# A change to a kernel

A Trainium2 kernel in raw Bass. Each change is traced through the code before it is run; then its result is given, and at the end why.

## The inputs

From the reference program:

~~~python
D_MODEL = 1024
BATCH = 1
SEQ = 512
DEPTH = 1
DEC_BATCH = 8
DEC_SEQ = 1
PAST_LEN = 1024
PAGE_SIZE = 128
MIX_WIDTH = D_MODEL
RWKV_WIDTH = MIX_WIDTH // 2
RWKV_HEAD = 64
RWKV_HEADS = RWKV_WIDTH // RWKV_HEAD
W_LORA = 64
A_LORA = 64
G_LORA = 128
RWKV_COLS = 3 * RWKV_WIDTH + W_LORA + A_LORA + G_LORA
SWA_WIDTH = MIX_WIDTH - RWKV_WIDTH
SWA_HEAD = 64
SWA_HEADS = SWA_WIDTH // SWA_HEAD
SWA_KV_HEADS = 2
KV_WIDTH = SWA_KV_HEADS * SWA_HEAD
SWA_COLS = SWA_WIDTH + 2 * KV_WIDTH
IN_COLS = RWKV_COLS + SWA_COLS
WINDOW = 128
BLOCK = 128
ROPE_THETA = 10000.0
MEM_TOKENS = 256
X_HEADS = 4
X_HEAD = 128
X_WIDTH = X_HEADS * X_HEAD
N_GROUPS = 4
EXPERTS_PER_GROUP = 8
TOP_K = 2
EXPERT_HIDDEN = 128
NORM_EPS = 1e-5
GN_EPS = 64e-5
L2_EPS = 1e-12
kernel_name = 'hymba_rwkv7_swa_sink_hmoe_step'
F32 = jnp.float32
~~~

The reference program's inputs, by name, type and shape:

~~~text
x_prompt: float32 [1, 512, 1024]
x_sample: float32 [8, 1, 1024]
mem_prompt: float32 [1, 256, 1024]
state_rwkv_shift: float32 [1, 8, 1792]
state_rwkv_wkv: float32 [1, 8, 8, 64, 64]
cache_swa_k: float32 [1, 8, 128, 2, 64]
cache_swa_v: float32 [1, 8, 128, 2, 64]
cache_mem_k: float32 [1, 8, 256, 4, 128]
cache_mem_v: float32 [1, 8, 256, 4, 128]
norm_mix: float32 [1, 1024]
w_in: float32 [1, 1024, 2560]
mu_shift: float32 [1, 1792]
w_decay0: float32 [1, 512]
w_decay_up: float32 [1, 64, 512]
a0: float32 [1, 512]
w_a_up: float32 [1, 64, 512]
w_g_up: float32 [1, 128, 512]
k_k: float32 [1, 512]
k_a: float32 [1, 512]
r_k: float32 [1, 8, 64]
ln_x_w: float32 [1, 512]
ln_x_b: float32 [1, 512]
attn_sink: float32 [1, 8]
w_out: float32 [1, 1024, 1024]
norm_cross: float32 [1, 1024]
norm_mem: float32 [1, 1024]
w_cq: float32 [1, 1024, 512]
w_ck: float32 [1, 1024, 512]
w_cv: float32 [1, 1024, 512]
w_co: float32 [1, 512, 1024]
norm_ffn: float32 [1, 1024]
w_group_router: float32 [1, 1024, 4]
b_group_router: float32 [1, 4]
w_expert_router: float32 [1, 1024, 32]
b_expert_router: float32 [1, 32]
w_exp_gate: float32 [1, 4, 8, 1024, 128]
w_exp_up: float32 [1, 4, 8, 1024, 128]
w_exp_down: float32 [1, 4, 8, 128, 1024]
norm_final: float32 [1024]
~~~

## The kernel

This version passes the check below. Parts that the changes do not touch are left out, as marked.

~~~python
from contextlib import ExitStack
import numpy as np
import concourse.bass as bass
from concourse import mybir
F32 = mybir.dt.float32
I32 = mybir.dt.int32
U32 = mybir.dt.uint32
ALU = mybir.AluOpType
ACT = mybir.ActivationFunctionType
X = mybir.AxisListType.X
P = 128
D = 1024
KD = D // P
SEQ = 512
NS = 8
NT = SEQ + NS
HALF = NT // 2
TILES = SEQ // P
# ... lines 19 to 23 left out
RW = 14
# ... lines 25 to 31 left out
KAPPA = float(np.exp(-0.5))
NEG = -1e30
NE = 32
FH = 128
PAIRS_E = 2 * NT
BS = 64
# ... lines 38 to 44 stand in the diff
FRONT_ORDER = [("proj", 12), ("proj", 13), ("proj", 14), ("lora_in", 0), ("proj", 15), ("mT", 0), ("lora", 0), ("mem", 0),
               ("proj", 4), ("proj", 5), ("proj", 6), ("proj", 7), ("proj", 0), ("pre", 0), ("proj", 1), ("pre", 1),
               ("sums", 0), ("post", 0), ("proj", 2), ("sums", 1), ("pre", 2), ("post", 1), ("proj", 3), ("proj", 8),
               ("sums", 2), ("pre", 3), ("post", 2), ("proj", 9), ("proj", 10), ("sums", 3), ("post", 3),
               ("proj", 11), ("proj", 16), ("proj", 17), ("proj", 18), ("proj", 19)]
RECUR_ORDER = [("tok", 0, 0), ("AB", 0, 0), ("AB", 0, 1), ("N0", 0, 0), ("level", 0, 0), ("level", 0, 1),
               ("sample", 0, 0)] + [("level", 0, k) for k in range(2, 6)] + [("fin", 0, 0)]
for _t in range(1, TILES):
    RECUR_ORDER += [("tok", _t, 0), ("U", _t - 1, 0)] + [("sample", 0, 1)] * (_t == 1) + \
# ... lines 54 to 67 left out
def tile_rows(t):
    return P if t < TILES else NS
def bank_plan():
# ... lines 71 to 87 left out
    for what, t, n in RECUR_ORDER:
# ... lines 89 to 96 left out
        else:
            g += {"tok": [(("tok", t, i), "a") for i in range(3)],
# ... lines 99 to 107 left out
                  "vk": [(("vtok",), "a"), (("kvout",), "a")],
# ... lines 109 to 135 left out
def small_kernel(nc, A, O):
    plan = bank_plan()
    place = {key: n for n, (key, _) in enumerate(plan)}
    rank, count = {}, {"v": 0, "a": 0}
    for key, e in plan:
        count[e] += 1
        rank[key] = (e, count[e])
# ... lines 143 to 149 stand in the diff
                start = at["_end"]
                at["_end"] = start + words
            at[name] = start
            return arena[:, start:start + words]
        at["_end"] = 0
# ... lines 155 to 158 left out
        tri = region("tri", P)
        sel = region("sel", 5 * P).rearrange("p (a t) -> p a t", a=5)
        cosT = region("cosT", NT)
        sinT = region("sinT", NT)
        misc = region("misc", MISC)
# ... lines 164 to 174 left out
        shiftS = region("shiftS", RW * NS).rearrange("p (j n) -> p j n", j=RW)
        PC = region("PC", 32).rearrange("p (c n) -> p c n", c=4)
        wS = region("wS", 32).rearrange("p (c n) -> p c n", c=4)
        hA = region("hA", KD * NT).rearrange("p (k n) -> p k n", k=KD)
        hB = region("hB", KD * NT).rearrange("p (k n) -> p k n", k=KD)
        ring = [region(f"ring{i}", 4096) for i in range(3)]
        PR = region("PR", RW * (NT + 1)).rearrange("p (j n) -> p j n", j=RW)
        SQ = region("SQ", SW * NT).rearrange("p (j n) -> p j n", j=SW)
        B0 = region("B0", 4 * NT).rearrange("p (c n) -> p c n", c=4)
        B1 = region("B1", 4 * NT).rearrange("p (c n) -> p c n", c=4)
        xreg = region("x", 5 * D)
        x = xreg.rearrange("p (t n) -> p t n", t=5)
# ... lines 187 to 193 stand in the diff
        junk = arena[:, at["B0"]:at["B0"] + D]
        prow = arena[:, at["B0"] + 1100:at["B0"] + 1100 + P]
        srow = arena[:, at["B1"]:at["B1"] + RCOLS]
        sg = arena[:, at["x"]:at["x"] + 2080].rearrange("p (c n) -> p c n", c=4)
        aa = arena[:, at["x"] + 2080:at["x"] + 4160].rearrange("p (c n) -> p c n", c=4)
        reset = arena[:, at["x"] + 4160:at["x"] + 4160 + SEQ]
        tmp = [arena[:, at["x"] + 4672 + i * NT:at["x"] + 4672 + (i + 1) * NT] for i in range(9)]
        assert at["x"] + 4672 + 9 * NT <= at["_end"] and at["tokV"] == at["x"] + 5 * D
# ... lines 202 to 204 left out
        Xi = arena[:, at["x"]:at["x"] + 1024].rearrange("p (h t) -> p h t", h=H)
        Mi = [arena[:, at["x"] + 1024 * (1 + i):at["x"] + 1024 * (2 + i)].rearrange("p (h t) -> p h t", h=H)
              for i in range(2)]
        Ni = [arena[:, at["x"] + 1024 * (3 + i):at["x"] + 1024 * (4 + i)].rearrange("p (h t) -> p h t", h=H)
# ... lines 209 to 217 left out
        SS = arena[:, at["hB"] + 2080:at["hB"] + 2080 + 2048].rearrange("p (i j) -> p i j", i=32)
# ... lines 219 to 223 left out
        svt6 = ring[0][0:NS, 0:3072].rearrange("p (a n) -> p a n", a=6)
        ysr = ring[1][0:NS, 512:1024]
        shiftO = arena[0:9, at["tokV"]:at["tokV"] + RCOLS]
        wkvO = ring[1][0:64, 0:512]
        RK = [hA.rearrange("p k n -> p (k n)")[:, i * NT:(i + 1) * NT] for i in range(2)]
        hAf = arena[:, at["hA"]:at["hA"] + KD * NT]
        vtok = hAf[:, 1040:1552].rearrange("p (t n) -> p t n", t=4)
        PTa = hAf[:, 1552:3600].rearrange("p (h a q) -> p h a q", h=H, a=2)
        PTc = arena[:, at["tokV"]:at["tokV"] + 1024].rearrange("p (h a q) -> p h a q", h=XH, a=2)
        kvO = hAf[:, 3600:3984]
        Sm = [ring[2][:, 2048 * i:2048 * (i + 1)] for i in range(2)]
        ropeT = lora[:, 0:HALF]
        SmW = [arena[:, at[f"B{1 - i}"]:at[f"B{1 - i}"] + 2048] for i in range(2)]
        ysq = ring[2][:, 0:4 * NT].rearrange("p (c n) -> p c n", c=4)
        ydev = B0
        Kc = arena[:, at["tokV"]:at["tokV"] + 1024].rearrange("p (b n) -> p b n", b=NS)
        Vc = arena[:, at["tokV"] + 1024:at["tokV"] + 2048].rearrange("p (b n) -> p b n", b=NS)
        kTs = STr[:, 0:1024].rearrange("p (b s) -> p b s", b=NS)
        QD = STr[:, 1024:1088].rearrange("p (b c e) -> p b c e", b=NS, c=4)
        sT = STr[:, 2048:2048 + 64]
        pTs = STr[:, 2112:2112 + 64]
        xn = [arena[:, at["PR"] + i * D:at["PR"] + (i + 1) * D] for i in range(2)]
        kv_ring = [arena[:, at["PR"] + (2 + i) * 1024:at["PR"] + (3 + i) * 1024].rearrange("p (a n) -> p a n", a=2)
# ... lines 247 to 249 left out
            return kv_ring[b] if b < 4 else late[b - 4]
        KT = [arena[:, at["B1"] + i * 1024:at["B1"] + (i + 1) * 1024].rearrange("p (h a s) -> p h a s", h=XH, a=2)
              for i in range(2)]
# ... lines 253 to 261 stand in the diff
        NW = len(wslots)
        we = [arena[:, w:w + 3072].rearrange("p (a n) -> p a n", a=3) for w in wslots]
        xg = [arena[:, at["hA"] + i * D:at["hA"] + (i + 1) * D] for i in range(NB3)]
        yb = [arena[0:BS, at["B0"] + i * D:at["B0"] + (i + 1) * D] for i in range(NB3)]
        xTe = [arena[:, at["PR"] + 6 * D + i * KD * BS:at["PR"] + 6 * D + (i + 1) * KD * BS]
               .rearrange("p (k n) -> p k n", k=KD) for i in range(2)]
        silu, act_f = [arena[:, at["maskAB"] + i * P:at["maskAB"] + (i + 1) * P] for i in range(2)]
        silu, act_e = silu[0:BS], act_f[0:BS]
        actT = arena[:, at["maskAB"] + 2 * P:at["maskAB"] + 2 * P + BS]
        gfin = arena[:, at["tokV"] + 1024:at["tokV"] + 2048]
        wr = STr[:, 256:256 + KD * 36].rearrange("p (k n) -> p k n", k=KD)
        rbias = STr[:, 544:580]
        ydt = [arena[:, at["ring0"] + i * 2048:at["ring0"] + (i + 1) * 2048].rearrange("p (j n) -> p j n", j=2)
               for i in range(5)]
        hBf = arena[:, at["hB"]:at["hB"] + KD * NT]
        off = [0]
        def route_region(n, dt=None):
            v = hBf[:, off[0]:off[0] + n]
            off[0] += n
            return v if dt is None else v.bitcast(dt)
        T5 = TILES + 1
        Lg = route_region(T5 * 36).rearrange("p (t n) -> p t n", t=T5)
        Le = route_region(T5 * NE).rearrange("p (t n) -> p t n", t=T5)
        Ta = route_region(T5 * NE).rearrange("p (t n) -> p t n", t=T5)
        oh = [route_region(T5 * NE).rearrange("p (t n) -> p t n", t=T5) for _ in range(2)]
        ohg = route_region(T5 * 4).rearrange("p (t n) -> p t n", t=T5)
        Mk = route_region(T5 * NE).rearrange("p (t n) -> p t n", t=T5)
        RC = route_region(6 * NE)
# ... lines 290 to 304 stand in the diff
        ids = [route_region(1, I32)[0:BS] for _ in range(NB3)]
        onesm = route_region(P)
        scrap = route_region(5)
        assert off[0] <= KD * NT
# ... lines 309 to 315 stand in the diff
        evac = {"v": sem("emptied_by_vector"), "a": sem("emptied_by_scalar")}
        s_const = sem("constants_loaded")
        s_par = sem("params_loaded")
# ... lines 319 to 353 left out
        s_cache = sem("window_rows_loaded")
        s_newkv = sem("new_window_rows_written")
# ... lines 356 to 363 left out
        s_rope = sem("keys_rotated")
        s_rw = sem("router_weights_loaded")
        s_hn = [sem(f"normed_rows_written{i}") for i in range(2)]
# ... lines 367 to 377 stand in the diff
        s_wd = [sem(f"down_loaded{i}") for i in range(NW)]
        s_osc = sem("beyond_rows_scattered")
        s_free = sem("beyond_block_may_start")
# ... lines 381 to 402 left out
        s_kvw = sem("prompt_window_rows_written")
# ... lines 404 to 415 left out
        def done(eng, key):
            e, k = rank[key]
            eng.wait_ge(evac[e], k)
# ... lines 419 to 425 left out
        block = ctx.enter_context(nc.Block())
        w_in = A["w_in"][0].rearrange("(p k) n -> p k n", k=KD)
        loads = []
        for i, grp in enumerate((3, "w_ck", "w_cv", 1, 0, 2, 4)):
# ... lines 430 to 440 left out
        for key, s, _, _ in loads:
# ... lines 442 to 451 left out
        def _(sp):
# ... lines 453 to 461 left out
            sp.dma_start(srow[0:NS, :], A["state_rwkv_shift"][0]).then_inc(s_par, 16)
            for i, name in enumerate(("norm_mix", "norm_mem", "norm_cross", "norm_ffn")):
# ... lines 464 to 466 left out
            sp.dma_start(x[0:NS, 4, :], A["x_sample"][:, 0, :]).then_inc(s_x[4], 16)
            for i in range(3):
                key, s, src, k = loads[i]
                sp.dma_start(weights(key, k), src).then_inc(s_w[s], 16)
                if i == 0:
                    sp.dma_start(arena[:, P:at["gains"]], c[:, P:at["gains"]]).then_inc(s_const, 16)
                    sp.dma_start(memX, A["mem_prompt"][0].rearrange("(t p) n -> p t n", p=P)).then_inc(s_mem, 16)
                    sp.dma_start(lora[0:64, :], A["w_decay_up"][0]).then_inc(s_const, 16)
                    sp.dma_start(lora[64:128, :], A["w_a_up"][0]).then_inc(s_const, 16)
                    sp.dma_start(gup, A["w_g_up"][0]).then_inc(s_const, 16)
            row = A["attn_sink"]
            sp.dma_start(sinks[:, 0:H], bass.AP(row.tensor, row.offset, [[0, P], [1, H]])).then_inc(s_sink, 16)
            sp.dma_start(sinks[0:64, H:H + 1], bass.AP(row.tensor, row.offset, [[0, NS], [1, H], [1, 1]])) \
# ... lines 480 to 486 left out
            sp.dma_start(O["prompt_mem_k"][0, 0].rearrange("(t p) h d -> p t (h d)", p=P), mkS).then_inc(s_mout, 16)
            done(sp, ("mv", 1))
            sp.dma_start(O["prompt_mem_v"][0, 0].rearrange("(t p) h d -> p t (h d)", p=P), mv).then_inc(s_mout, 16)
            done(sp, ("shift_out", 3))
            sp.dma_start(O["prompt_shift"][0], shiftO[0:1, :]).then_inc(s_shout, 16)
            sp.dma_start(O["sample_shift"][0], shiftO[1:9, :]).then_inc(s_shout, 16)
            for kv in "kv":
                sp.dma_start(O[f"sample_swa_{kv}"][0, :, 0:P - 1], A[f"cache_swa_{kv}"][0, :, 1:P]) \
# ... lines 495 to 502 left out
            for a in range(5):
                src = vec_d[a].rearrange("b (h j) -> (b h) j", j=HD)
                src = bass.AP(src.tensor, src.offset, [[HD, NS * H], [0, 2], [1, HD]])
# ... lines 506 to 508 left out
            sp.dma_start(O["sample_wkv"][0].rearrange("b h (u i) j -> (b h u) (i j)", u=2),
# ... lines 510 to 513 left out
            sp.wait_ge(full, place[("Y", 2)] + 1)
            sp.dma_start(ysr, ys_d).then_inc(s_ysl, 16)
            sp.wait_ge(full, place[("WT", 3)] + 1)
# ... lines 517 to 525 stand in the diff
            done(sp, ("ysT",))
            for i in range(n_early, n_early + 2):
                key, s, src, k = loads[i]
# ... lines 529 to 545 stand in the diff
            sp.wait_ge(s_fin, 1)
            for b in range(4):
                memory_load("k", b, kv_ring[b], s_kvr[b])
# ... lines 549 to 553 left out
            for b in range(4, NS):
                if b == 6:
                    for m in range(4, NS):
# ... lines 557 to 565 left out
            sp.dma_start(rbias[:, 0:4], bass.AP(b1.tensor, b1.offset, [[0, P], [1, 4]])).then_inc(s_rw, 16)
            sp.dma_start(rbias[:, 4:36], bass.AP(b2.tensor, b2.offset, [[0, P], [1, NE]])).then_inc(s_rw, 16)
            sp.dma_start(gfin, bass.AP(b3.tensor, b3.offset, [[0, P], [1, D]])).then_inc(s_rw, 16)
# ... lines 569 to 571 left out
            def load_expert(i, e, gu, dn):
                sp.dma_start(we[i][:, 0, :], wge[bass.ds(e, 1)].rearrange("a p n -> (a p) n")).then_inc(gu, 16)
                sp.dma_start(we[i][:, 1, :], wue[bass.ds(e, 1)].rearrange("a p n -> (a p) n")).then_inc(gu, 16)
                sp.dma_start(we[i][:, 2, :], wde[bass.ds(e, 1)].rearrange("a p n -> (a p) n")).then_inc(dn, 16)
            for t in range(T5):
# ... lines 577 to 584 stand in the diff
            sp.wait_ge(s_hn[0], 48)
            sp.wait_ge(s_hn[1], 32)
# ... lines 587 to 594 stand in the diff
                    sp.wait_ge(s_eid, 1)
                    load_expert(i, it * NW + i, s_wgu[i], s_wd[i])
            for i in range(NB3):
# ... lines 598 to 600 left out
            with sp.If(beyond > 0):
                with sp.Fori(0, OVER) as n:
                    sp.wait_ge(s_free, n + 1)
                    sp.wait_ge(s_eid, 1)
                    e = sp.value_load(eidI[0:1, bass.ds(n, 1)], min_val=0, max_val=NE - 1)
# ... lines 606 to 610 left out
            for t in range(T5):
                R = tile_rows(t)
                sp.dma_start(ydt[t][0:R, :, :], prow_d[t * P:t * P + R]).then_inc(s_yl[t], 16)
            for t in range(T5):
                R = tile_rows(t)
                sp.wait_ge(s_res, t + 1)
                dst = O["y_prompt"][0, t * P:(t + 1) * P, :] if t < TILES else O["y_sample"][:, 0, :]
                sp.dma_start(dst, x[0:R, t, :]).then_inc(s_out, 16)
            sp.wait_ge(s_out, 16 * (2 + T5))
        @block.gpsimd
        def _(pool):
# ... lines 622 to 624 left out
            for n in range(NCH):
                cols = slice(n * CH, (n + 1) * CH)
                inv = small[:, 8:40].rearrange("p (c n) -> p c n", c=4)[:, :, n:n + 1].to_broadcast([P, 4, CH])
# ... lines 628 to 631 left out
            def link(ins):
                chained[0] += 1
                ins.then_inc(s_pch, 1)
                pool.wait_ge(s_pch, chained[0])
            tt = pool.tensor_tensor
            pool.wait_ge(s_svl, 16 * 7)
            a_, b_, k_, w_, r_ = [sv[:, i, :].unsqueeze(1).to_broadcast([P, 32, HD]) for i in range(5)]
            tt(Stmp, SS, a_, ALU.mult).then_inc(s_sa, 1)
            link(tt(SS, SS, w_, ALU.mult))
            pool.wait_ge(s_ssa, 1)
            link(tt(Stmp, b_, ssa.unsqueeze(2).to_broadcast([P, 32, HD]), ALU.mult))
# ... lines 643 to 656 stand in the diff
            def wait(sem, value):
                pool.wait_ge(sem, value)
                pool.wait_ge(s_idx, 1)
# ... lines 660 to 665 left out
            def gather(i, b):
                pool.tensor_copy(idg[i], tokI[0:BS, bass.ds(b, 1)]).then_inc(s_idc, 1)
            def scatter_index(i, b):
                pool.tensor_copy(ids[i], pidI[0:BS, bass.ds(b, 1)]).then_inc(s_idc, 1)
            def start_gather(i, signal=None):
                pool.indirect_dma_start(xg[i][0:BS], None, hn_d, bass.IndirectOffsetOnAxis(idg[i].bitcast(U32), 0),
                                        bounds_check=NT - 1, oob_is_err=False).then_inc(signal or s_gx[i], 16)
            def start_scatter(i):
                pool.indirect_dma_start(pair_d, bass.IndirectOffsetOnAxis(ids[i].bitcast(U32), 0), yb[i], None,
                                        bounds_check=PAIRS_E - 1, oob_is_err=False).then_inc(s_ys[i], 16)
# ... lines 676 to 702 left out
            with pool.If(beyond > 0):
                pool.memset(scrap, 0.0).then_inc(s_free, 1)
                with pool.Fori(0, OVER) as n:
                    wait(s_free, n + 1)
                    pool.tensor_copy(idg[0], tokI[0:BS, bass.ds(n + NE, 1)]).then_inc(s_idc, 1)
                    pool.tensor_copy(ids[0], pidI[0:BS, bass.ds(n + NE, 1)]).then_inc(s_idc, 1)
# ... lines 709 to 712 left out
                    pool.indirect_dma_start(pair_d, bass.IndirectOffsetOnAxis(ids[0].bitcast(U32), 0), yb[0], None,
                                            bounds_check=PAIRS_E - 1, oob_is_err=False).then_inc(s_osc, 16)
# ... lines 715 to 718 left out
        def _(pe):
            last = [None]
            def mm(out, lhsT, rhs, start=True, stop=True):
                last[0] = pe.matmul(out, lhsT, rhs, start=start, stop=stop, skip_group_check=True)
            def tr(out, in_):
                n = in_.shape[0]
                last[0] = pe.transpose(out, in_, ident[0:n, 0:n])
# ... lines 726 to 764 left out
            def lora_products():
                pe.wait_ge(s_const, 64)
# ... lines 767 to 1027 left out
            pe.wait_ge(s_cache, 64)
# ... lines 1029 to 1102 left out
            def prompt_values(t):
# ... lines 1104 to 1113 left out
                for h in range(XH):
                    for a in range(2):
                        mm(o[:, h * P:(h + 1) * P], mv[:, a, h * P:(h + 1) * P], PTc[:, h, a, :], a == 0, a == 1)
                close()
            def keys_T(b):
                pe.wait_ge(s_kvr[b % 4], 16 * (b // 4 + 1))
                for st in range(2):
                    o = reuse(pe, ("ckT", b, st))
                    for h in range(XH):
                        tr(o[:, h * P:(h + 1) * P], kv_ring[b % 4][:, st, h * P:(h + 1) * P])
                    close()
            def sample_scores(b):
                done(pe, ("ckT", b, 1))
                o = reuse(pe, ("cs", b))
                for st in range(2):
                    for h in range(XH):
                        mm(o[:, 4 * st + h:4 * st + h + 1], KT[b % 2][:, h, st, :], qT[:, h, SEQ + b:SEQ + b + 1])
# ... lines 1131 to 1135 left out
            for st in range(2):
                tr(o[0:32, st * P:(st + 1) * P], csS[:, st, :])
# ... lines 1138 to 1140 left out
            for st in range(2):
                tr(o[:, st * 32:(st + 1) * 32], Sm[1][0:32, st * P:(st + 1) * P])
# ... lines 1143 to 1145 left out
            for b in range(NS):
# ... lines 1147 to 1150 left out
                for h in range(XH):
                    for st in range(2):
                        mm(o[:, 4 * b + h:4 * b + h + 1], values_of(b)[:, st, h * P:(h + 1) * P],
# ... lines 1154 to 1158 left out
            for t in range(TILES + 1):
                R = tile_rows(t)
                for n in range(2):
                    o = reuse(pe, ("wc", t, n))
                    for h in range(XH):
                        mm(o[0:R, :], yT[:, h, t * P:t * P + R], weights(("w_co",), 4)[:, h, n * 512:(n + 1) * 512],
# ... lines 1165 to 1169 left out
            for t in range(T5):
                R = tile_rows(t)
                o = reuse(pe, ("route", t))
                for k in range(KD):
                    mm(o[0:R, 0:36], hA[:, k, t * P:t * P + R], wr[:, k, :], k == 0, k == KD - 1)
# ... lines 1175 to 1188 stand in the diff
            bY = [banks[4], banks[5]]
            def rows_T(i, b, r):
                pe.wait_ge(s_gx[i % NB3], r * 32 + (i // NB3 * 16 + 16))
# ... lines 1192 to 1258 left out
        def _(act):
            chain = [0]
            def link(ins):
                chain[0] += 1
                ins.then_inc(a_ch, 1)
                act.wait_ge(a_ch, chain[0])
# ... lines 1265 to 1280 left out
            def projected(key, o):
                _, j, s = key
                dst = PR[:, j, 1 + s * HALF:1 + (s + 1) * HALF] if j < RW else SQ[:, j - RW, s * HALF:(s + 1) * HALF]
                return act.copy(dst, o[:, 0:HALF])
            def lora_sigmoid(key, o):
                name, c, s = key
                dst, bias = (sg, "w_decay0") if name == "lora_w" else (aa, "a0")
# ... lines 1288 to 1294 left out
            for what, n in FRONT_ORDER:
                if what == "proj":
                    from_psum([("proj", n, s) for s in range(2)], projected)
                elif what == "lora_in":
                    act.wait_ge(s_mix, 2)
                    link(act.activation(PR[0:64, 12, 1:1 + NT], PR[0:64, 12, 1:1 + NT], ACT.Tanh))
                    act.activation(PR[:, 13, 1:1 + NT], PR[:, 13, 1:1 + NT], ACT.Sigmoid).then_inc(s_act, 1)
# ... lines 1302 to 1321 left out
            for i in range(6):
                o = filled(act, ("svec", i))
                act.copy(svt6[:, i, :], o[0:NS, :]).then_inc(evac["a"], 1)
# ... lines 1325 to 1339 left out
            for what, t, n in RECUR_ORDER:
                if what == "vk":
                    o = filled(act, ("vtok",))
                    act.copy(vtok, o[:, :].rearrange("p (t n) -> p t n", t=4)).then_inc(evac["a"], 1)
                    o = filled(act, ("kvout",))
                    link(act.copy(kvO[:, 0:P], o[:, 0:P]))
                    act.copy(kvO[0:NS, P:3 * P], o[0:NS, P:3 * P]).then_inc(evac["a"], 1)
# ... lines 1347 to 1428 left out
            act.activation(Ta[:, :, 0:4], Ta[:, :, 0:4], ACT.Exp).then_inc(s_exp2, 1)
# ... lines 1430 to 1465 left out
        def _(dve):
            chain = [0]
            def link(ins):
                chain[0] += 1
                ins.then_inc(v_ch, 1)
                dve.wait_ge(v_ch, chain[0])
            tt, ts, stt = dve.tensor_tensor, dve.tensor_scalar, dve.scalar_tensor_tensor
# ... lines 1473 to 1478 left out
            dve.tensor_copy(shiftS, o[:, 0:RW * NS].rearrange("p (j n) -> p j n", j=RW)).then_inc(evac["v"], 1)
            def first_rows(t):
# ... lines 1481 to 1485 left out
                ts(rows, rows, ms, None, ALU.mult).then_inc(s_xn, 1)
# ... lines 1487 to 1521 left out
            def before_sums(c, mixed):
# ... lines 1523 to 1530 left out
                stt(B1[:, c, :], R_, pcol("r_k", c), K_, ALU.mult, ALU.mult).then_inc(s_rk, 1)
# ... lines 1532 to 1577 left out
            def softmax(n, rows, heads, W, sink):
# ... lines 1579 to 1585 left out
                ts(neg, mx, -1.0, None, ALU.mult).then_inc(s_max, 1)
            def normalise(n, rows, heads, W, sink):
# ... lines 1588 to 1594 left out
                tt(sm, sm, sums.unsqueeze(2).to_broadcast([rows, heads, W]), ALU.mult).then_inc(s_prob, 1)
# ... lines 1596 to 1606 left out
            for what, t, n in RECUR_ORDER:
                hs = slice(n * HALF, (n + 1) * HALF)
                if what == "sample" and n == 0:
                    dve.wait_ge(s_sa, 1)
                    dve.tensor_reduce(ssa, Stmp, X, ALU.add).then_inc(s_ssa, 1)
                elif what == "sample":
                    dve.wait_ge(s_ss, 1)
                    link(tt(Stmp, SS, sv[:, 4, :].unsqueeze(1).to_broadcast([P, 32, HD]), ALU.mult))
                    dve.tensor_reduce(sy, Stmp, X, ALU.add).then_inc(s_ss, 1)
# ... lines 1616 to 1665 left out
                elif what == "fin":
                    for key, dst in (("akv", akv), ("G", Gt)):
                        o = filled(dve, (key, t))
                        dve.tensor_copy(dst, o[:, :]).then_inc(evac["v"], 1)
# ... lines 1670 to 1709 left out
            for g in range(2):
                o = filled(dve, ("ss", g))
                dve.tensor_copy(sT.rearrange("p (b g m) -> p b g m", b=NS, g=2)[:, :, g, :],
                                o[:, 0:32].rearrange("p (b m) -> p b m", b=NS)).then_inc(evac["v"], 1)
            o = filled(dve, ("ssT",))
            ts(SmW[0][0:64, 0:P], o[0:64, 0:P], HD ** -0.5, None, ALU.mult).then_inc(evac["v"], 1)
# ... lines 1716 to 1731 left out
            def residual(key, first, gi, hkey):
# ... lines 1733 to 1740 left out
                for t in range(TILES + 1):
# ... lines 1742 to 1749 left out
                    ts(xn[t % 2][0:R, :], x[0:R, t, :], ms, None, ALU.mult).then_inc(s_xn2, 1)
# ... lines 1751 to 1753 left out
            def gained(hkey, t, gi):
                R = tile_rows(t)
                for i in range(2):
                    o = filled(dve, (hkey, t, i))
                    g = gains[:, gi, 4 * i:4 * i + 4].unsqueeze(2).to_broadcast([P, 4, R])
                    tt(hA[:, 4 * i:4 * i + 4, t * P:t * P + R],
                       o[:, :].rearrange("p (k n) -> p k n", k=4)[:, :, 0:R], g, ALU.mult).then_inc(evac["v"], 1)
            dve.wait_ge(s_kvw, 32)
            residual("wo", 0, 2, "xT2")
            for what, n in CROSS_ORDER:
                if what == "xs":
                    sm = Sm[(5 + n) % 2][:, 0:1024].rearrange("p (h s) -> p h s", h=XH)
                    for i in range(2):
                        o = filled(dve, ("xs", n, i))
                        ts(sm[:, 2 * i:2 * i + 2, :], o[:, :].rearrange("p (n s) -> p n s", n=2), P ** -0.5, None,
# ... lines 1769 to 1780 left out
            ts(Sm[1][0:32, 0:MT], o[0:32, 0:MT], P ** -0.5, None, ALU.mult).then_inc(evac["v"], 1)
# ... lines 1782 to 1786 left out
            o = filled(dve, ("co",))
            dve.tensor_copy(yT[:, 0:4, SEQ:NT], o[:, 0:4 * NS].rearrange("p (b h) -> p h b", h=XH)) \
                .then_inc(evac["v"], 1)
# ... lines 1790 to 1798 stand in the diff
                tt(Lg[0:R, t, :], o[0:R, 0:36], rbias[0:R, :], ALU.add).then_inc(evac["v"], 1)
            done(dve, ("route", 4))
            def wide(a, n):
                return a.unsqueeze(2).to_broadcast([P, T5, n])
            def first_max(src, n, top, out):
                io = iota[:, 0:n].unsqueeze(1).to_broadcast([P, T5, n])
                link(dve.tensor_reduce(top, src, X, ALU.max))
                link(tt(out, src, wide(top, n), ALU.is_lt))
                link(stt(out, out, 100.0, io, ALU.mult, ALU.add))
                link(dve.tensor_reduce(mi, out, X, ALU.min))
                link(tt(out, io, wide(mi, n), ALU.is_equal))
            lg, le = Lg[:, :, 0:4], Lg[:, :, 4:36]
            first_max(lg, 4, gmx, ohg)
            tt(Ta[:, :, 0:4], lg, wide(gmx, 4), ALU.subtract).then_inc(s_exp1, 1)
            dve.wait_ge(s_exp2, 1)
            link(dve.tensor_reduce(psel, Ta[:, :, 0:4], X, ALU.add))
            link(dve.reciprocal(psel, psel))
            link(ts(ohg, ohg, -NEG, NEG, ALU.mult, ALU.add))
            for t in range(T5):
                tt(Le[:, t, :].rearrange("p (g e) -> p g e", g=4), le[:, t, :].rearrange("p (g e) -> p g e", g=4),
                   ohg[:, t, :].unsqueeze(2).to_broadcast([P, 4, 8]), ALU.add)
            link(dve.memset(small[:, 44:45], 0.0))
            first_max(Le, NE, m1, oh[0])
            link(stt(Le, oh[0], NEG, Le, ALU.mult, ALU.add))
            first_max(Le, NE, m2, oh[1])
            tt(ee, m2, m1, ALU.subtract).then_inc(s_exp1, 1)
            for j in range(2):
                link(tt(oh[j], oh[j], wide(valid, NE), ALU.mult))
            tt(Mk, oh[0], oh[1], ALU.add).then_inc(s_mk, 1)
            dve.wait_ge(s_exp2, 2)
            link(ts(m1, ee, 1.0, None, ALU.add))
# ... lines 1830 to 1835 left out
            cnt_e = RC[:, T5 * NE:]
            link(ts(nb, cnt_e, float(BS - 1), None, ALU.add))
            link(dve.tensor_copy(nbI, nb))
            link(ts(nbI, nbI, BSHIFT, None, ALU.arith_shift_right))
            link(dve.tensor_copy(nb, nbI))
            link(ts(nb, nb, -1.0, 0.0, ALU.add, ALU.max))
            link(dve.tensor_tensor_scan(cum, zer, nb, 0.0, ALU.mult, ALU.add))
            link(tt(nb, cum, nb, ALU.subtract))
            link(stt(nb, nb, float(NE - 1), iota[:, 0:NE], ALU.add, ALU.subtract))
            rk = RC[:, 0:T5 * NE].rearrange("p (t e) -> p t e", t=T5)
            link(ts(far, rk, float(BS), None, ALU.is_ge))
            link(tt(far, far, nb.unsqueeze(1).to_broadcast([P, T5, NE]), ALU.mult))
            link(tt(far, far, iota[:, 0:NE].unsqueeze(1).to_broadcast([P, T5, NE]), ALU.add))
# ... lines 1849 to 1859 stand in the diff
            link(ts(eid[:, 0:OVER], eid[:, 0:OVER], float(NE - 1), None, ALU.min))
# ... lines 1861 to 1868 stand in the diff
                g = gains[:, 3, :].unsqueeze(2).to_broadcast([P, KD, BS])
                return tt(xTe[i % 2], bX[:, 0:KD * BS].rearrange("p (k n) -> p k n", k=KD), g, ALU.mult)
            def rows_out(i, b):
# ... lines 1872 to 1904 left out
            def combined(t):
                R = tile_rows(t)
                dve.wait_ge(s_yl[t], 16)
                link(stt(x[0:R, t, :], ydt[t][0:R, 0, :], cw[0][0:R, t:t + 1], x[0:R, t, :], ALU.mult, ALU.add))
                stt(x[0:R, t, :], ydt[t][0:R, 1, :], cw[1][0:R, t:t + 1], x[0:R, t, :], ALU.mult, ALU.add) \
                    .then_inc(s_comb, 1)
            def final_rows(t):
# ... lines 1912 to 1915 left out
                stt(x[0:R, t, :], x[0:R, t, :], ms, gfin[0:R, :], ALU.mult, ALU.mult).then_inc(s_res, 1)
            combined(0)
            for t in range(1, T5):
                combined(t)
                final_rows(t - 1)
            final_rows(T5 - 1)
# ... lines 1922 to 1926 left out
_OUTS = [('y_prompt', (1, 512, 1024)), ('y_sample', (8, 1, 1024)), ('prompt_shift', (1, 1, 1792)),
         ('prompt_wkv', (1, 1, 8, 64, 64)), ('prompt_swa_k', (1, 1, 128, 2, 64)),
         ('prompt_swa_v', (1, 1, 128, 2, 64)), ('prompt_mem_k', (1, 1, 256, 4, 128)),
         ('prompt_mem_v', (1, 1, 256, 4, 128)), ('sample_shift', (1, 8, 1792)), ('sample_wkv', (1, 8, 8, 64, 64)),
         ('sample_swa_k', (1, 8, 128, 2, 64)), ('sample_swa_v', (1, 8, 128, 2, 64))]
def tables():
    i = np.arange(P)
    ident = np.eye(P, dtype=np.float32)
    bones = (i[:, None] // HD == i[None, :] // HD).astype(np.float32)
    strict = bones * (i[:, None] < i[None, :])
    incl = bones * (i[:, None] <= i[None, :])
    diff = i[:, None] + P - np.arange(2 * P)[None, :]
    band = np.where((diff >= 0) & (diff < P), 0.0, NEG)
    tri = (i[:, None] < i[None, :]).astype(np.float32)
    swap = ((i[:, None] ^ 32) == i[None, :]).astype(np.float32)
    dup = [((i[:, None] // HD == g) & (i[:, None] % HD == i[None, :] % HD)).astype(np.float32) for g in range(2)]
    dsw = [((i[:, None] // HD == g) & ((i[:, None] % HD) ^ 32 == i[None, :] % HD)).astype(np.float32)
           for g in range(2)]
    pos = np.concatenate([np.arange(SEQ), np.full(NS, 1024)]).astype(np.float32)
    inv = (np.float32(10000.0) ** (-np.arange(32, dtype=np.float32) * np.float32(2.0) / np.float32(64)))
    ang = (pos[None, :] * inv.astype(np.float32)[:, None]).astype(np.float32)
# ... lines 1948 to 1957 stand in the diff
    import concourse.bacc as _bacc
    from concourse.bass_utils import run_bass_kernel_spmd as _run
    nc = _bacc.Bacc("TRN2", target_bir_lowering=False, num_devices=1)
    arrays, A, O = {}, {}, {}
    for name in _INS:
        a = np.ascontiguousarray(inputs[name])
        arrays[f"in_{name}"] = a
        A[name] = nc.dram_tensor(f"in_{name}", a.shape, mybir.dt.from_np(a.dtype), kind="ExternalInput").ap()
    c = tables()
    arrays["in_tables"] = c
    A["c_tables"] = nc.dram_tensor("in_tables", c.shape, F32, kind="ExternalInput").ap()
    for name, shape in _OUTS:
        O[name] = nc.dram_tensor(f"out_{name}", shape, F32, kind="ExternalOutput").ap()
    small_kernel(nc, A, O)
    r = _run(nc, [arrays], core_ids=[0])
    return tuple(r.results[0][f"out_{name}"] for name, _ in _OUTS)
~~~

## The check

Each version is built for the chip and then run in the instruction-level simulator with its race detector on. The run must end, and the outputs must be finite and agree with the reference within bounds. A version can fail by a data race, a semaphore race, a deadlock, NaN or inf, wrong values, a read of memory that it has not written, or a refusal by the build. The simulator fills memory that was never written with NaN and refuses most reads of bytes that still belong to an earlier tile.

## Change 1, to the kernel above

~~~diff
--- before.py
+++ after.py
@@ -38,7 +38,8 @@
 BSHIFT = BS.bit_length() - 1
 OVER = (PAIRS_E - 1) // BS
 NBLK = NE + OVER
-MISC = NBLK + 16
+COUNT = max(NBLK, BS)
+MISC = COUNT + 16
 BANKS = 8
 PAR_ROWS = (("mu_shift", 14), ("w_decay0", 4), ("a0", 4), ("k_k", 4), ("k_a", 4), ("r_k", 4), ("ln_x_w", 4),
             ("ln_x_b", 4))
@@ -143,7 +144,7 @@
     with ExitStack() as ctx:
         def sem(name):
             return ctx.enter_context(nc.semaphore(name))
-        arena = ctx.enter_context(nc.sbuf_tensor("arena", [P, 53150], F32))
+        arena = ctx.enter_context(nc.sbuf_tensor("arena", [P, 53166], F32))
         at = {}
         def region(name, words, start=None):
             if start is None:
@@ -187,7 +188,7 @@
         tokV = region("tokV", TILES * 512).rearrange("p (t n) -> p t n", t=TILES)
         STr = region("ST", 9 * 256)
         ST = STr.rearrange("p (s c i) -> p s c i", s=9, c=4)
-        assert at["_end"] <= 53150, at["_end"]
+        assert at["_end"] <= 53166, at["_end"]
         memT = arena[:, at["hB"]:at["hB"] + KD * MT].rearrange("p (k n) -> p k n", k=KD)
         memX = arena[:, at["hB"] + 2080:at["hB"] + 2080 + 2048].rearrange("p (t n) -> p t n", t=2)
         mkS = arena[:, at["hB"] + 2080:at["hB"] + 2080 + 1024].rearrange("p (t n) -> p t n", t=2)
@@ -253,9 +254,9 @@
         csS = STr[:, 0:64].rearrange("p (a n) -> p a n", a=2)
         cpS = STr[:, 64:128].rearrange("p (a n) -> p a n", a=2)
         qT = SQ[:, 0:4, :]
-        iota = misc[:, 0:NBLK]
-        pair_no = misc[:, NBLK:NBLK + 10].rearrange("p (t j) -> p t j", j=2)
-        valid = misc[:, NBLK + 10:NBLK + 15]
+        iota = misc[:, 0:COUNT]
+        pair_no1 = misc[:, COUNT:COUNT + 10]
+        valid = misc[:, COUNT + 10:COUNT + 15]
         NB3 = 4
         wslots = [at["ring0"] + i * 3072 for i in range(4)] + [at["SQ"], at["lora"], at["PR"], at["PR"] + 3072]
         assert at["stat"] - at["lora"] == 3072
@@ -290,15 +291,20 @@
         slot_all = route_region(T5 * NE).rearrange("p (t n) -> p t n", t=T5)
         gmx, psel, m1, m2, mi, ee = [route_region(T5) for _ in range(6)]
         cw = [route_region(T5) for _ in range(2)]
-        sl = [route_region(T5) for _ in range(2)]
-        slI = [route_region(T5, I32) for _ in range(2)]
+        J = 2 * T5
+        slot = route_region(J)
+        slot_block = route_region(J)
+        slot_blockI = route_region(J, I32)
+        in_block = route_region(J * NBLK).rearrange("p (j b) -> p j b", j=J)
+        in_row = route_region(J * BS).rearrange("p (j r) -> p j r", j=J)
         nb, cum, zer = [route_region(NE) for _ in range(3)]
         big = route_region(OVER * NE).rearrange("p (b e) -> p b e", b=OVER)
         far = route_region(T5 * NE).rearrange("p (t n) -> p t n", t=T5)
         eid = route_region(OVER + 1)
         eidI = route_region(OVER + 1, I32)
         nbI = route_region(NE, I32)
-        slot_rows = route_region(BS)
+        pid = route_region(NBLK)
+        none = route_region(NBLK)
         pidI = route_region(NBLK, I32)
         tokI = route_region(NBLK, I32)
         idg = [route_region(1, I32)[0:BS] for _ in range(NB3)]
@@ -309,7 +315,6 @@
         banks = [ctx.enter_context(nc.psum_tensor(f"bank{i}", [P, 512], F32)) for i in range(BANKS)]
         vec_d = nc.dram_tensor("vec_d", (6, NS, 512), F32, kind="Internal").ap()
         hn_d = nc.dram_tensor("hn_d", (NT, D), F32, kind="Internal").ap()
-        slot_d = nc.dram_tensor("slot_d", (NBLK * BS, 1), F32, kind="Internal").ap()
         pair_d = nc.dram_tensor("pair_d", (PAIRS_E, D), F32, kind="Internal").ap()
         ys_d = nc.dram_tensor("ys_d", (NS, 512), F32, kind="Internal").ap()
         full = sem("psum_full")
@@ -367,11 +372,7 @@
         s_mk = sem("choices_ready")
         s_exp1 = sem("router_exponents_ready")
         s_exp2 = sem("router_exponentials_done")
-        s_init = sem("slot_table_cleared")
-        s_sinit = sem("slot_table_written")
         s_slot = sem("slots_ready")
-        s_scat = sem("slots_scattered")
-        s_srow = sem("slot_rows_loaded")
         s_eid = sem("expert_ids_ready")
         s_idx = sem("row_indices_ready")
         s_wgu = [sem(f"gate_up_loaded{i}") for i in range(NW)]
@@ -517,9 +518,20 @@
             for t in range(TILES):
                 sp.dma_start(x[:, t, :], A["x_prompt"][0, t * P:(t + 1) * P, :]).then_inc(s_xr[t], 16)
             sp.dma_start(x[0:NS, 4, :], A["x_sample"][:, 0, :]).then_inc(s_xr[4], 16)
+            done(sp, ("kvout",))
+            sp.dma_start(O["prompt_swa_k"][0, 0].rearrange("p h d -> p (h d)"), kvO[:, 0:P]).then_inc(s_kvw, 16)
+            sp.dma_start(O["prompt_swa_v"][0, 0].rearrange("p h d -> p (h d)"), vtok[:, 3, :]).then_inc(s_kvw, 16)
+            for i, kv in enumerate("kv"):
+                sp.dma_start(O[f"sample_swa_{kv}"][0, :, P - 1].rearrange("b h d -> b (h d)"),
+                             kvO[0:NS, (1 + i) * P:(2 + i) * P]).then_inc(s_newkv, 16)
+            sp.wait_ge(s_newkv, 32)
             done(sp, ("wkvT",))
             for kv, dst in (("k", Kc), ("v", Vc)):
                 sp.dma_start(dst[0:P - 1, :, :], A[f"cache_swa_{kv}"][0, :, 1:P].rearrange("b p h d -> p b (h d)")) \
+                    .then_inc(s_cache, 16)
+            for kv, dst in (("k", Kc), ("v", Vc)):
+                sp.dma_start(dst[P - 1:P, :, :],
+                             O[f"sample_swa_{kv}"][0:1, :, P - 1].rearrange("a b h d -> a b (h d)")) \
                     .then_inc(s_cache, 16)
             sp.dma_start(O["prompt_wkv"][0, 0].rearrange("h i j -> i h j"),
                          wkvO.rearrange("i (h j) -> i h j", h=H)).then_inc(s_wkvo, 16)
@@ -529,17 +541,6 @@
                 if i == n_early + 1:
                     sp.wait_ge(s_wkvo, 16)
                 sp.dma_start(weights(key, k), src).then_inc(s_w[s], 16)
-            done(sp, ("kvout",))
-            sp.dma_start(O["prompt_swa_k"][0, 0].rearrange("p h d -> p (h d)"), kvO[:, 0:P]).then_inc(s_kvw, 16)
-            sp.dma_start(O["prompt_swa_v"][0, 0].rearrange("p h d -> p (h d)"), vtok[:, 3, :]).then_inc(s_kvw, 16)
-            for i, kv in enumerate("kv"):
-                sp.dma_start(O[f"sample_swa_{kv}"][0, :, P - 1].rearrange("b h d -> b (h d)"),
-                             kvO[0:NS, (1 + i) * P:(2 + i) * P]).then_inc(s_newkv, 16)
-            sp.wait_ge(s_newkv, 32)
-            for kv, dst in (("k", Kc), ("v", Vc)):
-                sp.dma_start(dst[P - 1:P, :, :],
-                             O[f"sample_swa_{kv}"][0:1, :, P - 1].rearrange("a b h d -> a b (h d)")) \
-                    .then_inc(s_cache, 16)
             def memory_load(kv, b, dst, signal):
                 src = A[f"cache_mem_{kv}"][0, b]
                 sp.dma_start(dst, src.rearrange("(a p) h d -> p a (h d)", p=P)).then_inc(signal, 16)
@@ -577,8 +578,6 @@
                 R = tile_rows(t)
                 sp.wait_ge(s_xn2, 6 + t)
                 sp.dma_start(hn_d[t * P:t * P + R, :], xn[t % 2][0:R, :]).then_inc(s_hn[t % 2], 16)
-            sp.wait_ge(s_init, 1)
-            sp.dma_start(slot_d.rearrange("(b p) a -> b (p a)", p=BS), slot_rows[0:NBLK, :]).then_inc(s_sinit, 16)
             sp.wait_ge(full, place[("wc", 4, 1)] + 1)
             for i in range(6):
                 load_expert(i, i, s_wgu[i], s_wd[i])
@@ -587,8 +586,6 @@
             sp.wait_ge(full, place[("xT3", 4, 1)] + 1)
             for i in range(6, 8):
                 load_expert(i, i, s_wgu[i], s_wd[i])
-            sp.wait_ge(s_scat, 16 * 2 * T5)
-            sp.dma_start(slot_rows[0:NBLK, :], slot_d.rearrange("(b p) a -> b (p a)", p=BS)).then_inc(s_srow, 16)
             with sp.Fori(1, NE // NW) as it:
                 for i in range(NW):
                     sp.wait_ge(s_pY, it * NW + (i + 1 - NW))
@@ -643,14 +640,6 @@
             link(tt(SS, SS, Stmp, ALU.add))
             link(tt(Stmp, k_, svv.unsqueeze(2).to_broadcast([P, 32, HD]), ALU.mult))
             tt(SS, SS, Stmp, ALU.add).then_inc(s_ss, 1)
-            pool.wait_ge(s_sinit, 16)
-            pool.wait_ge(s_slot, 1)
-            pool.wait_ge(s_const, 64)
-            for t in range(T5):
-                for j in range(2):
-                    pool.indirect_dma_start(slot_d, bass.IndirectOffsetOnAxis(slI[j][:, t:t + 1].bitcast(U32), 0),
-                                            pair_no[:, t, j:j + 1], None, bounds_check=NBLK * BS - 1,
-                                            oob_is_err=False).then_inc(s_scat, 16)
             pool.wait_ge(s_idx, 1)
             for i in range(2):
                 pool.wait_ge(s_hn[i], 16 * (3 - i))
@@ -1175,14 +1164,16 @@
                 close()
             pe.wait_ge(s_mk, 1)
             o = reuse(pe, ("ranks",))
-            for t in range(T5 + 1):
-                lhs = [(onesm, u) for u in range(min(t, T5))] + ([(tri, t)] if t < T5 else [])
-                for n, (m, u) in enumerate(lhs):
-                    mm(o[:, t * NE:(t + 1) * NE], m, Mk[:, u, :], n == 0, n == len(lhs) - 1)
+            for t in range(T5):
+                later = T5 - t
+                mm(o[:, (t + 1) * NE:(T5 + 1) * NE].rearrange("p (u e) -> p u e", u=later), onesm,
+                   Mk[:, t, :].unsqueeze(1).to_broadcast([P, later, NE]), t == 0, t == T5 - 1)
+                mm(o[:, t * NE:(t + 1) * NE], tri, Mk[:, t, :], False, True)
             close()
-            pe.wait_ge(s_srow, 16)
+            pe.wait_ge(s_slot, 1)
             o = reuse(pe, ("slots",))
-            tr(o[0:BS, 0:NBLK], slot_rows[0:NBLK, :])
+            for j in range(J):
+                mm(o[0:BS, 0:NBLK], in_row[:, j, :], in_block[:, j, :], j == 0, j == J - 1)
             close()
             done(pe, ("slots",))
             bX, bG, bA = banks[0], [banks[2], banks[6]], banks[3]
@@ -1790,9 +1781,7 @@
             residual("wc", 5, 3, "xT3")
             link(dve.memset(Lg, 0.0))
             dve.memset(onesm, 1.0)
-            dve.memset(zer, 1.0)
-            dve.memset(slot_rows, 1e6).then_inc(s_init, 1)
-            dve.wait_ge(s_init, 1)
+            link(dve.memset(zer, 1.0))
             for t in range(T5):
                 R = tile_rows(t)
                 o = filled(dve, ("route", t))
@@ -1849,11 +1838,19 @@
             link(stt(slot_all, far, float(BS), rk, ALU.mult, ALU.add))
             link(ts(mi, valid, -1e6, 1e6, ALU.mult, ALU.add))
             for j in range(2):
+                sj = slot[:, j * T5:(j + 1) * T5]
                 link(tt(Ta, oh[j], slot_all, ALU.mult))
-                link(dve.tensor_reduce(sl[j], Ta, X, ALU.add))
-                link(tt(sl[j], sl[j], mi, ALU.add))
-            link(dve.tensor_copy(slI[0], sl[0]))
-            dve.tensor_copy(slI[1], sl[1]).then_inc(s_slot, 1)
+                link(dve.tensor_reduce(sj, Ta, X, ALU.add))
+                link(tt(sj, sj, mi, ALU.add))
+            link(dve.tensor_copy(slot_blockI, slot))
+            link(ts(slot_blockI, slot_blockI, BSHIFT, None, ALU.arith_shift_right))
+            link(dve.tensor_copy(slot_block, slot_blockI))
+            link(stt(slot, slot_block, float(-BS), slot, ALU.mult, ALU.add))
+            tt(in_block, iota[:, 0:NBLK].unsqueeze(1).to_broadcast([P, J, NBLK]),
+               slot_block.unsqueeze(2).to_broadcast([P, J, NBLK]), ALU.is_equal)
+            link(tt(in_row, iota[:, 0:BS].unsqueeze(1).to_broadcast([P, J, BS]),
+                    slot.unsqueeze(2).to_broadcast([P, J, BS]), ALU.is_equal))
+            tt(in_row, in_row, pair_no1.unsqueeze(2).to_broadcast([P, J, BS]), ALU.mult).then_inc(s_slot, 1)
             link(tt(big, cum.unsqueeze(1).to_broadcast([P, OVER, NE]),
                     iota[:, 0:OVER].unsqueeze(2).to_broadcast([P, OVER, NE]), ALU.is_le))
             link(dve.tensor_reduce(eid[:, 0:OVER], big, X, ALU.add))
@@ -1861,8 +1858,10 @@
             link(dve.tensor_copy(eid[:, OVER:OVER + 1], cum[:, NE - 1:NE]))
             dve.tensor_copy(eidI, eid).then_inc(s_eid, 1)
             o = filled(dve, ("slots",))
-            dve.tensor_copy(pidI[0:BS], o[0:BS, 0:NBLK]).then_inc(evac["v"], 1)
+            link(ts(none[0:BS], o[0:BS, 0:NBLK], 0.5, 1e6, ALU.is_lt, ALU.mult))
+            stt(pid[0:BS], o[0:BS, 0:NBLK], -1.0, none[0:BS], ALU.add, ALU.add).then_inc(evac["v"], 1)
             done(dve, ("slots",))
+            link(dve.tensor_copy(pidI[0:BS], pid[0:BS]))
             ts(tokI[0:BS], pidI[0:BS], 1, None, ALU.arith_shift_right).then_inc(s_idx, 1)
             bX, bG, bY = banks[0], [banks[2], banks[6]], banks[4]
             def rows_gained(i):
@@ -1948,10 +1947,10 @@
     cos = np.tile(np.cos(ang), (4, 1))
     sin = np.tile(np.concatenate([-np.sin(ang), np.sin(ang)]), (2, 1))
     misc = np.zeros((P, MISC), np.float32)
-    misc[:, 0:NBLK] = np.arange(NBLK)
+    misc[:, 0:COUNT] = np.arange(COUNT)
     tok = np.arange(TILES + 1)[None, :] * P + i[:, None]
-    misc[:, NBLK:NBLK + 10] = (2 * tok[:, :, None] + np.arange(2)).reshape(P, 10)
-    misc[:, NBLK + 10:NBLK + 15] = tok < NT
+    misc[:, COUNT:COUNT + 10] = (2 * tok[:, None, :] + np.arange(2)[:, None] + 1).reshape(P, 10)
+    misc[:, COUNT + 10:COUNT + 15] = tok < NT
     parts = [ident, bones, strict, incl, strict, incl, band, tri, swap, dup[0], dup[1], dsw[0], dsw[1], cos, sin, misc]
     return np.concatenate(parts, axis=1).astype(np.float32)
 def kernel(**inputs):
~~~

### Trace

1. Hunks in order.
- COUNT = max(NBLK, BS), MISC = COUNT + 16, arena 53150 to 53166.
- `iota`, `pair_no1` and `valid` are re-sliced in `misc`.
- hB gains `slot`, `slot_block`, `slot_blockI`, `in_block`, `in_row`, `pid` and `none`, and loses `sl`, `slI` and `slot_rows`.
- DRAM `slot_d` goes, with s_init, s_sinit, s_scat and s_srow.
- SP: the kvout stores and the row P-1 cache loads move earlier; the slot table DMAs go.
- Pool: ten scatters and three waits go.
- PE: the ranks matmuls are regrouped, and slots becomes ten matmuls.
- DVE: memsets, one-hot construction, and decoding of slots.
- tables(): new widths and pair order.

2. Sizes. PAIRS_E = 1040, OVER = 1039//64 = 16, NBLK = 48, COUNT = 64. MISC goes from 64 to 80, so +16 words, equal to the arena growth. The arena is 53166*4 = 212664 bytes; 208 KiB is 212992, leaving 328. The Trainium skill gives about 208 KiB usable after the scratch. The previous arena left 392, and whether small builder constants also live there is not printed. The table also widens by 16, and the load `c[:, P:at["gains"]]` follows the region widths.

3. hB total in words. Lg 180, Le 160, Ta 160, oh 320, ohg 20, Mk 160, RC 192, slot_all 160: 1352. Six T5 vectors and cw: 1392. Three J vectors: 1422. in_block 480: 1902. in_row 640: 2542. nb, cum, zer: 2638. big 512: 3150. far: 3310. eid and eidI: 3344. nbI: 3376. pid, none, pidI, tokI: 3568. ids and idg: 3576. onesm: 3704. scrap: 3709. The assert allows 4160.

4. Do the shifted regions now overwrite live hB data? SS and mkS start at offset 2080. The old layout put far at 2020..2180, partly inside SS, and onesm at 2414..2542, inside SS; onesm now lies at 3576..3704. SS is stored by one DMA, so its completion covers every column. The writes start after `residual("wc", 5, 3, "xT3")`, which needs PE's wc matmuls, later in PE order than the memory attention products. The definitions on lines 219 to 223 and 247 to 249 are left out, so a further tenant cannot be named; any cross-attention operand of PE would be finished by then.

5. Moved SP block. Can `done(sp, ("kvout",))` hang before the wkvT wait? kvout is produced under `what == "vk"` in the RECUR_ORDER loop. The next weight loads SP issues after that point are `range(n_early, n_early + 2)`, which were behind `done(sp, ("ysT",))`. PE's `wait_ge(s_cache, 64)` stands at line 1028, beyond the recurrence part. SP has already waited for `("WT", 3)`. The position of vk is left out, but nothing printed makes it depend on a later SP load.

6. Is tokV overwritten too early by row P-1? Those loads still follow `done(sp, ("wkvT",))`. They read DRAM rows stored by kvO, and `wait_ge(s_newkv, 32)` stands in front: two stores of 16 each. As the Trainium skill says for dependent DMAs, the completion semaphore at its full count is the order needed. s_cache still reaches 4*16 = 64 and is consumed only at 64. `dve.wait_ge(s_kvw, 32)` still protects hA.

7. Ranks matmuls. Trip t=0: onesm by Mk0 into columns 32..191, five copies, start True. This clears the bits over the whole bank in all four quadrants, so the tri product into 0..31 with start False overwrites. Does the tri write for t=1 into 32..63 add? The bits were set by t=0, so ones*Mk0 + tri*Mk1. t=2: onesm into 96..191, tri into 64..95. t=4: later=1, onesm into 160..191, tri into 128..159. Column group 5 receives all five sums. This equals the former result; no second start=True clears anything. Shapes are [P, later, 32] on both sides, at most 160 columns.

8. Slot arithmetic. For j, `sj` covers j*5..j*5+4. tables() builds [P,2,5] from tok[:, None, :] and arange(2)[:, None], so column j*5+t holds 2*tok+j+1: the same order. Example: slot 130 gives block 2, then 130 - 128 = 2. Invalid rows of t=4 hold 1e6: block 15625, never equal to an iota below 48, so in_block is 0. The conversion, shift, conversion back and subtraction are each linked.

9. One-hot hazards. `tt(in_block, ...)` carries no increment. Can PE read it before it lands? The following in_row comparison is linked, and only then is the multiply issued with s_slot. ScalarE and VectorE queues are strict FIFO by the Trainium skill, and a later op's semaphore covers the earlier ops; s_slot sits on the second op after in_block, and PE waits for it. The in-place multiply of in_row comes after that link. iota is 64 wide, so `iota[:, 0:BS]` stays inside it, and constants were already read by first_max.

10. Slots matmuls. lhsT [128,64], rhs [128,48], out [64,48], start only for j=0, stop for j=9. Output [r,b] sums pair+1 where row and block match. Are two pairs ever in one slot? Near ranks use e*64+rk. Ranks of 64 or more use (cum_prev+31)*64+rk, beginning at block 32. The two experts of a token differ and ranks are strict in token, so slots are unique. Values reach 1040 in fp32 operands with a single nonzero term.

11. Decoding. Empty: 0 < 0.5 gives 1e6, pid 999999, tokI 499999, both beyond the bounds 1039 and 519, skipped with oob_is_err False. First pair: 1 gives 0. Pair 1039: 1040 gives 1039, token 519. `none` is linked before stt; stt has one PSUM and one SBUF tensor, which is legal. evac increments once, on the final PSUM read. `done` then orders pid before the copy to pidI, which is linked before tokI.

12. Removed waits. s_init: zer's memset is now linked, with Lg and onesm before it on the same queue, and s_mk follows later. Pool's s_slot and s_const waits served the scatters; `pool.wait_ge(s_idx, 1)` lies downstream of s_slot through PE and DVE. SP's s_scat wait is gone, but the loop waits s_pY for slot reuse and `s_eid` stands before loading expert contents past it. The order DVE ranks, s_slot, PE slots, DVE decode has no cycle: DVE signals s_slot before `filled(dve, ("slots",))`.

13. Weighing. No fault is found on the printed lines. The riskiest new access is PE's read of in_block, closed by the linked in_row comparison ahead of the s_slot increment. The remaining doubt is the 328 bytes of SBUF headroom and the hB tenants on omitted lines. The forecast is a pass.

Verdict before the run: it passes the check (chance of passing: 87 in 100).

### Result

The version passed the check.

## Why change 1 passed

A near version failed with a data race:

~~~text
RaceCondition: Single-core race (core 0)
WRITE(pair_d) without proper synchronization with prior op WRITE(pair_d) that updates rows_scattered0 to 16, but this WRITE only waited on rows_scattered0 >= 0. Both are SDMA packets (numbered per (queue, engine) ring, over the whole run, in the order their producers registered them): prior is packet #5 on SWDGE queue 0 (qPoolDynamic) engine 2; current is packet #7 on SWDGE queue 0 (qPoolDynamic) engine 4: different SDMA engines of one queue, and nothing but a waited semaphore orders packets across engines. Remedy: wait the earlier DMA's semaphore before issuing the later one, or keep every pa [cut]
[cut]
~~~

From that version to this one:

~~~diff
--- before.py
+++ after.py
@@ -1169,5 +1169,5 @@
                 mm(o[:, (t + 1) * NE:(T5 + 1) * NE].rearrange("p (u e) -> p u e", u=later), onesm,
                    Mk[:, t, :].unsqueeze(1).to_broadcast([P, later, NE]), t == 0, t == T5 - 1)
-                mm(o[:, t * NE:(t + 1) * NE], tri, Mk[:, t, :], t == 0, True)
+                mm(o[:, t * NE:(t + 1) * NE], tri, Mk[:, t, :], False, True)
             close()
             pe.wait_ge(s_slot, 1)
~~~

The riskiest place is the regrouped ranks product, where six column groups share one PSUM bank. The deciding rule is the Trainium skill's on PSUM: a start-flagged matmul clears the written bits of the whole 2 KiB bank in its quadrants, and a later unflagged write overwrites where the bit is clear.

Here only the `onesm` product of t = 0 has start true. `mm(o[:, t * NE:(t + 1) * NE], tri, Mk[:, t, :], False, True)` never clears, so Mk0's counts in columns 32 to 191 keep their bits and later products add.

The near version had `t == 0` in that argument. Its `tri` product came after the wide one and cleared the bits of columns 32 to 191. At t = 1 both products then overwrote, so groups 1 to 5 lost Mk0. Tiles 0 and 1 could then get equal ranks, and so the same slot, for one expert. `in_row` by `in_block` sums the colliding pair numbers, which can give another pair's row. The message fits: two writes of `pair_d` by scatters that nothing orders. Which rows met is likely, not printed. With unique slots each row is written once, so the scatters need no order among themselves.

The replaced code ran each group's products to the end before the next group's start flag, so its clears hit only finished sums.

The trace in hindsight. Step 7 decided it: it followed the start flags over the whole bank and found no second clear. Step 10 supplied the link to `pair_d` by showing that slots are unique. Recounted: hB ends at 3709 of 4160 words, the arena stays within about 208 KiB, s_cache reaches 64, and an empty slot gives 999999 and 499999. Steps 4 and 5 rested partly on left-out lines, the other tenants of hB and the place of the vk step in RECUR_ORDER. The pass settles, for the simulator, the doubts on arena space, on hB reuse and on a hang from the moved SP block. A chip was not run.

To carry over. When accumulation groups that share a PSUM bank and quadrants are interleaved instead of finished one by one, list every start flag in issue order and check that none after the first falls while another group's sum is still to be added to.
